# A change to a kernel

A Trainium2 kernel in Tile. Each change is traced through the code before it is run; then its result is given, and at the end why.

## The inputs

From the reference program:

~~~python
D_MODEL = 1024
BATCH = 1
SEQ = 512
DEPTH = 1
CHUNK = 64
N_META = 16
QBLK = 128
SB_HEADS = 8
SB_HEAD_DIM = D_MODEL // SB_HEADS
DF_HEADS = 8
DF_HEAD_DIM = D_MODEL // (2 * DF_HEADS)
SB_W = SB_HEADS * SB_HEAD_DIM
DF_QK_W = DF_HEADS * 2 * DF_HEAD_DIM
DF_V_W = DF_HEADS * 2 * DF_HEAD_DIM
IN_W = 3 * SB_W + 2 * DF_QK_W + DF_V_W
D_FF = -(-(8 * D_MODEL) // (3 * 256)) * 256
EPS = 1e-6
kernel_name = 'hybrid_stickbreak_diffattn_block'
_drawn_inputs = setup_inputs
def setup_inputs(seed: int = 0) -> dict:
    key = jax.random.key(seed)
    ks = jax.random.split(key, 20)
    f32 = jnp.float32
    nrm = lambda k, shape, scale: (jax.random.normal(k, shape, f32) * scale)
    gain = lambda k, shape: 1.0 + 0.05 * jax.random.normal(k, shape, f32)
    return {
        'x': jax.random.normal(ks[0], (BATCH, SEQ, D_MODEL), f32),
        'meta': nrm(ks[1], (N_META, D_MODEL), 1.0),
        'norm_mix_g': gain(ks[2], (DEPTH, D_MODEL)),
        'w_in': nrm(ks[3], (DEPTH, D_MODEL, IN_W), D_MODEL ** -0.5),
        'w_gate': nrm(ks[4], (DEPTH, D_MODEL, 2 * D_MODEL), D_MODEL ** -0.5),
        'b_gate': nrm(ks[5], (DEPTH, 2 * D_MODEL), 0.1),
        'lam_q1': nrm(ks[6], (DEPTH, DF_HEAD_DIM), 0.1),
        'lam_k1': nrm(ks[7], (DEPTH, DF_HEAD_DIM), 0.1),
        'lam_q2': nrm(ks[8], (DEPTH, DF_HEAD_DIM), 0.1),
        'lam_k2': nrm(ks[9], (DEPTH, DF_HEAD_DIM), 0.1),
        'subln_g': gain(ks[10], (DEPTH, 2 * DF_HEAD_DIM)),
        'w_br_sb': nrm(ks[11], (DEPTH, SB_W, D_MODEL), SB_W ** -0.5),
        'w_br_df': nrm(ks[12], (DEPTH, DF_V_W, D_MODEL), DF_V_W ** -0.5),
        'w_out': nrm(ks[13], (DEPTH, D_MODEL, D_MODEL), D_MODEL ** -0.5),
        'norm_ffn_g': gain(ks[14], (DEPTH, D_MODEL)),
        'w_ffn_gate': nrm(ks[15], (DEPTH, D_MODEL, D_FF), D_MODEL ** -0.5),
        'w_ffn_up': nrm(ks[16], (DEPTH, D_MODEL, D_FF), D_MODEL ** -0.5),
        'w_ffn_down': nrm(ks[17], (DEPTH, D_FF, D_MODEL), D_FF ** -0.5),
        'norm_final_g': gain(ks[18], (D_MODEL,)),
    }
def setup_inputs(seed=0):
    import zlib
    import numpy as np
    out = dict(_drawn_inputs(seed))
    spreads = {}
    factors = {'lam_q1': 172.336, 'lam_k2': 200.0, 'lam_k1': 8.0}
    for name, (base, spread) in spreads.items():
        noise = np.random.default_rng([zlib.crc32(name.encode()), seed]).standard_normal(out[name].shape)
        drawn = base * np.exp(spread * noise) if base else spread * noise
        out[name] = __import__('jax').numpy.asarray(drawn.astype(out[name].dtype))
    for name, factor in factors.items():
        out[name] = (out[name] * factor).astype(out[name].dtype)
    return out
~~~

## The kernel

This version passes the check below. Parts that the changes do not touch are left out, as marked.

~~~python
import math
from contextlib import ExitStack
import concourse.bass as bass
import concourse.tile as tile
from concourse import mybir
from concourse.masks import make_identity
from concourse._compat import with_exitstack
F32 = mybir.dt.float32
F32R = mybir.dt.float32r
BF16 = mybir.dt.bfloat16
AF = mybir.ActivationFunctionType
ALU = mybir.AluOpType
AX = mybir.AxisListType
P = 128
D = 1024
SEQ = 512
NM = 16
L = NM + SEQ
KT = D // P
# ... lines 20 to 23 left out
DFF = 2816
NFF = DFF // P
# ... lines 26 to 32 left out
STAGE, READY, START = 5, 3, 4
SEVEN = 2
@with_exitstack
def block_kernel(ctx: ExitStack, tc: tile.TileContext, x, meta, norm_mix_g, w_in, w_gate, b_gate,
                 lam_q1, lam_k1, lam_q2, lam_k2, subln_g, w_br_sb, w_br_df, w_out, norm_ffn_g,
                 w_ffn_gate, w_ffn_up, w_ffn_down, norm_final_g, out):
    nc = tc.nc
    PSUM = bass.MemoryType.PSUM
    w_in, w_gate, w_br_sb, w_br_df, w_out = (w[0].rearrange("(kt p) c -> p kt c", p=P) for w in (w_in, w_gate, w_br_sb, w_br_df, w_out))
    w_fg, w_fu, w_fd = (w[0].rearrange("(kt p) c -> p kt c", p=P) for w in (w_ffn_gate, w_ffn_up, w_ffn_down))
    const = ctx.enter_context(tc.tile_pool(name="const", bufs=1))
    wpool = ctx.enter_context(tc.tile_pool(name="wpool", bufs=4))
    xtp = ctx.enter_context(tc.tile_pool(name="xtp", bufs=1))
    small = ctx.enter_context(tc.tile_pool(name="small", bufs=4))
    ps_z = ctx.enter_context(tc.tile_pool(name="ps_z", bufs=2, space=PSUM))
    ps_mm = ctx.enter_context(tc.tile_pool(name="ps_mm", bufs=4, space=PSUM))
    def mm_tile():
        return ps_mm.tile([P, 512], F32, tag="mm", name="mm")
    def tr_tile():
        return ps_mm.tile([P, 512], F32, tag="mm", name="tr")
    def z_tile():
        return ps_z.tile([P, 2, 512], F32, tag="z", name="z")
    def use_table(name):
        tc.keep_in_program_order(nc.scalar.preload_act_table_set(name))
    LN_EXP = "natural_log_exp_and_others"
    use_table(LN_EXP)
    cast = {}
    def split(hi, lo, src, lo_eng=None, hi_copy=None):
# ... lines 61 to 66 stand in the diff
        stream.append((key, view, c0, 512, k0, k0 + 2))
    for h in range(NH):
        for i in (0, 1, 2) if h < SEVEN else (2, 1, 0):
            cols(("sb", h, i), w_in, i * D + h * P)
        if h > 2:
            rows(("y_sb", h - 3), w_br_sb, (h + 1) % 2 * 512, (h - 3) // 2 * 2)
    for h in range(NH):
        for i in range(3):
            cols(("df", h, i), w_in, (3 + i) * D + h * P)
        if h < 3:
            rows(("y_sb", h + 5), w_br_sb, (h + 1) % 2 * 512, (h + 5) // 2 * 2)
        else:
            rows(("y_df", h - 3), w_br_df, (h + 1) % 2 * 512, (h - 3) // 2 * 2)
    rows(("y_df", 5), w_br_df, 512, 4)
    cols(("gate", 0, 0), w_gate, 0)
    cols(("gate", 1, 0), w_gate, D)
    cols(("gate", 0, 1), w_gate, P)
    cols(("gate", 1, 1), w_gate, D + P)
    for i in range(2):
        rows(("y_df", 6 + i), w_br_df, i * 512, 6)
    for f in range(2, KT):
        for br in range(2):
            cols(("gate", br, f), w_gate, br * D + f * P)
# ... lines 90 to 101 stand in the diff
            ("a22", "t4", 0))
    for w, _, _ in DOWN:
        for k0 in DK:
            if w in raw_at:
                k, c0 = raw_at[w]
# ... lines 107 to 124 stand in the diff
    staged, loaded = [], {}
    fpools = {}
    ops = {}
    def sevens(key):
        return key[0] == "sb" and key[1] >= SEVEN
    def stage_one():
        n = len(staged)
        if n == len(stream):
            return False
        key, view, c0, cw, k0, k1 = stream[n]
        if n >= first_down + 3 and "slots" not in fpools:
            return False
        if key[0] == "fu" and key[1]:
            if "w" not in fpools:
                return False
            st = fpools["w"].tile([P, KT, P], F32, tag="wsu", bufs=2, name="wsu")
        elif sevens(key) and key[2] == 1:
            st = fpools["a"].tile([P, KT, P], F32, tag="wsu", name="wsu")
        else:
            slot = (n - first_down) % 7 - 3 if n >= first_down else -1
            if slot < 0:
                st = wpool.tile([P, 1024 // cw, cw], F32, tag="wst", bufs=3, name="wst")[:, 0:k1 - k0]
# ... lines 147 to 152 stand in the diff
    def stage(upto):
        while len(staged) < upto and stage_one():
            pass
    def parts(n):
        k, _, _, cw, k0, k1 = stream[n]
        loaded[k] = tuple(wpool.tile([P, 1024 // cw, cw], F32R, tag=t, name=t)[:, 0:k1 - k0] for t in ("wh", "wl"))
        return loaded[k]
    def generic(n):
        wh, wl = parts(n)
        split(wh, wl, staged[n], nc.gpsimd if n < 3 else None)
    K1, K2 = slice(0, 4), slice(4, 8)
    def chunk():
        return tuple(wpool.tile([P, KT, P], F32R, tag=t, name=t) for t in ("wh", "wl"))
    def c1(f, g, u, pool, bufs):
        wh, wl = chunk()
        split(wh, wl, g)
        ops[f, "a11"], ops[f, "a12"] = (wh[:, K1], wl[:, K1]), (wh[:, K2], wl[:, K2])
    def c2(f, g, u, pool, bufs):
        s = pool.tile([P, KT, P], F32, tag="s21", bufs=bufs, name="s21")
        nc.vector.tensor_tensor(s[:, K2], u[:, K1], u[:, K2], op=ALU.add)
        nc.vector.tensor_tensor(s[:, K1], s[:, K2], g[:, K1], op=ALU.add)
        wh, wl = chunk()
        split(wh, wl, s)
        ops[f, "s2"], ops[f, "s1"] = (wh[:, K1], wl[:, K1]), (wh[:, K2], wl[:, K2])
        ops[f, "s"] = s
    def c3(f, g, u, pool, bufs):
        nc.vector.tensor_tensor(u[:, K1], g[:, K1], u[:, K1], op=ALU.add)
        wh, wl = chunk()
        split(wh, wl, u)
        ops[f, "s3"], ops[f, "a22"] = (wh[:, K1], wl[:, K1]), (wh[:, K2], wl[:, K2])
    def c4(f, g, u, pool, bufs):
        s = ops[f, "s"]
        nc.vector.tensor_tensor(g[:, K2], s[:, K1], g[:, K2], op=ALU.add)
        wh, wl = chunk()
        split(wh[:, K1], wl[:, K1], g[:, K2])
        ops[f, "s4"] = wh[:, K1], wl[:, K1]
    prep, prep_at = [], {}
    for n in range(START, first_ffn):
        key = stream[n][0]
        fns = [] if sevens(key) else [generic]
        if sevens(key) and key[2] < 2:
            fns = [c1, c2, c3] if key[2] else [generic, c4]
        for fn in fns:
            prep_at[key if fn is generic else (fn, key[0:2])] = len(prep)
            prep.append((fn, n if fn is generic else key[0:2]))
    prepared = {"n": 0}
    def prepare(upto):
        for fn, f in prep[prepared["n"]:upto]:
            at = f if fn is generic else at_of[f + ((2,) if fn is c1 else (1,))]
            stage(at + STAGE - 1)
            if fn is generic:
                fn(f)
            else:
                u = at_of[f + (1,)]
                fn(f, staged[at_of[f + (2,)]], staged[u], fpools["a"], 1)
            prepared["n"] += 1
    def weights(key):
        at = at_of[key]
        if at < START:
            return loaded[key]
        if at >= first_ffn:
            return fpools["down"](key)
        prepare(prep_at[key] + (READY if at < at_of["df", 0, 0] else 2))
        return loaded[key]
    def mm3(ps, pairs, start=True, stop=True, skip=False):
        n = len(pairs)
        for i, (ah, al, bh, bl) in enumerate(pairs):
# ... lines 220 to 222 left out
    def proj(ps, w, act, tok, ks=(0, KT)):
        (wh, wl), (ah, al) = w, act
        mm3(ps, [(wh[:, k], wl[:, k], ah[:, k, tok], al[:, k, tok]) for k in range(*ks)], ks[0] == 0, ks[1] == KT)
    def halves(key, act, tok, evac, by_token=False):
# ... lines 227 to 239 left out
        def second():
            proj(cell["ps"], weights(key), act, tok, (4, KT))
# ... lines 242 to 245 left out
    xtp.tile([P, 48], F32, name="pad_x")
    xT_h = xtp.tile([P, KT, XP], F32R, tag="xT_h", name="xT_h")
    xT_l = xtp.tile([P, KT, XP], F32R, tag="xT_l", name="xT_l")
    xT = (xT_h, xT_l)
    ydram = ctx.enter_context(tc.tile_pool(name="ydram", bufs=1, space=bass.MemoryType.DRAM))
    y_count, y_out = [0], []
    tA = xtp.tile([P, 2, 2, 4, HL], F32R, tag="y_sb", name="tA")
    y_part = {n: [ydram.tile([P, SEQ], F32, name=f"{n}_{f}") for f in range(KT)] for n in ("y_sb", "y_df")}
    mid = ExitStack()
    opool = mid.enter_context(tc.tile_pool(name="opool", bufs=2))
# ... lines 256 to 265 left out
    stage(2)
    for t in range(2, NQ):
        nc.sync.dma_start(xs[:, t], xv[:, t])
    stage(4)
# ... lines 270 to 280 left out
    g_mix, g_ffn, bg = pcol[:, 0:8], pcol[:, 8:16], pcol[:, 16:32]
    def rstd(ss, n=1, scale=1.0 / D, more=None):
        v, r, u = (small.tile([P, n], F32, tag=f"rs_{c}{n}", name="rs", bufs=2 if n == 1 else 1) for c in "vru")
        nc.scalar.activation(r, ss, AF.Ln, scale=scale, bias=eps_t if more is None else more)
        nc.vector.tensor_scalar(v, ss, scale, EPS if more is None else more, op0=ALU.mult, op1=ALU.add)
        nc.scalar.activation(r, r, AF.Exp, scale=-0.5)
        def newton(steps=(0, 1, 2)):
            for i in steps:
                if i == 1:
                    nc.vector.tensor_scalar(u, u, -0.5, 1.5, op0=ALU.mult, op1=ALU.add)
                elif i == 2:
                    nc.vector.tensor_tensor(r, r, u, op=ALU.mult)
                elif n == 1:
# ... lines 294 to 302 left out
    ap_ = att.enter_context(tc.tile_pool(name="att", bufs=1))
# ... lines 304 to 317 left out
    def product(f, w, t, ps, start):
        (wh, wl), (th, tl) = ops[f, w], t
        mm3(ps, [(wh[:, k], wl[:, k], th[:, k], tl[:, k]) for k in range(4)], start, True, True)
    H1, H2 = slice(0, HL), slice(HL, L)
    xsum = {}
    def seven_units(f, vT, k_neg):
# ... lines 324 to 326 left out
        def run(w, t, i, start):
            prepare(prep_at[{"a": c1, "s": c2}[w[0]] if w in ("a11", "a12", "s1", "s2") else c4 if w == "s4" else c3, f] + READY)
            product(f, w, xsum[t], e[i], start)
        def u1():
            e.extend(mm_tile()[:, 0:HL] for _ in range(3))
            qq.extend((pair(), pair()))
            run("a11", "b11", 0, True)
            run("a12", "b21", 1, True)
            with tc.high_priority(offset=EVAC):
                nc.scalar.copy(qq[0][:, 0], e[0])
                nc.vector.tensor_tensor(vT[:, H1], e[1], qq[0][:, 0], op=ALU.add)
        def u2():
            run("s2", "t2", 0, False)
            with tc.high_priority(offset=EVAC):
                nc.scalar.copy(qq[0][:, 1], e[0])
            run("s1", "t1", 2, True)
        def u3():
            run("s3", "t3", 0, False)
            with tc.high_priority(offset=EVAC):
                nc.scalar.copy(qq[1][:, 0], e[0])
                nc.vector.scalar_tensor_tensor(qq[1][:, 1], e[2], -1.0, qq[1][:, 0], op0=ALU.mult, op1=ALU.subtract)
                k_neg(qq[1][:, 1], H2, 1.0)
        def u4():
            run("a22", "t4", 0, False)
            with tc.high_priority(offset=EVAC):
                k_neg(e[0], H1, -1.0)
            run("s4", "b22", 2, False)
            with tc.high_priority(offset=EVAC):
                nc.vector.tensor_tensor(vT[:, H2], e[2], qq[0][:, 1], op=ALU.add)
# ... lines 356 to 362 left out
    def sum_units():
        half = {"b11": (K1, H1), "b12": (K1, H2), "b21": (K2, H1), "b22": (K2, H2)}
        for n in ("b11", "b21", "b22"):
            xsum[n] = tuple(v[:, half[n][0], half[n][1]] for v in xT)
        for i, n in enumerate(("t1", "t2", "t3", "t4")):
            both = (tA, tB["t"])[i // 2]
            xsum[n] = both[:, 0, i % 2], both[:, 1, i % 2]
        sub, add = ALU.subtract, ALU.add
        def steps(ks):
            f = {n: opool.tile([P, 2, HL], F32, tag=f"sg{i % 2}", name="f_" + n) for i, n in enumerate(("t1", "t2", "t3", "t4"))}
            def whole(n, b):
                k, s = half[b]
                k = slice(k.start + ks.start, k.start + ks.stop)
                nc.vector.tensor_tensor(f[n], xT_h[:, k, s].bitcast(F32), xT_l[:, k, s].bitcast(F32), op=add)
            def cut(n, scale=1.0):
                th, tl = (v[:, ks] for v in xsum[n])
                nc.scalar.activation(th, f[n], AF.Copy, scale=scale)
                nc.vector.scalar_tensor_tensor(tl, f[n], scale, th.bitcast(F32), op0=ALU.mult, op1=sub)
            def s1():
                whole("t1", "b11")
                whole("t3", "b12")
                nc.vector.tensor_tensor(f["t1"], f["t1"], f["t3"], op=sub)
                whole("t2", "b22")
                nc.vector.tensor_tensor(f["t3"], f["t2"], f["t3"], op=sub)
                nc.vector.tensor_tensor(f["t2"], f["t1"], f["t2"], op=add)
            def s2():
                whole("t4", "b21")
                nc.vector.tensor_tensor(f["t4"], f["t2"], f["t4"], op=sub)
                cut("t2", -1.0)
                for n in ("t1", "t3", "t4"):
                    cut(n)
            return s1, s2
        return [u for ks in (slice(0, 2), slice(2, 4)) for u in steps(ks)]
    def v_units(key, d):
        vT = d["vT"] = ap_.tile([P, L], F32, tag="vT", bufs=1, name="vT")
        def turn():
# ... lines 399 to 406 left out
            nc.vector.tensor_tensor(vl, pv[:, 0:3], vh.bitcast(F32), op=ALU.subtract)
# ... lines 408 to 414 left out
    def attn_out(blocks, d, lo_rows, banks):
# ... lines 416 to 420 left out
        def turn(j, pt):
# ... lines 422 to 426 left out
            nc.vector.tensor_tensor(a_l[:, c], pt[:, 0:n], a_h[:, c].bitcast(F32), op=ALU.subtract)
        def turn_first():
            for j, pt in enumerate(banks()):
                turn(j, pt)
        def turn_rest():
            p2, pt = banks()
# ... lines 433 to 452 left out
    def sb_units(h):
# ... lines 454 to 459 left out
        def q_evac(ps):
            nc.scalar.activation(qh, ps, AF.Copy, scale=SB_SCALE)
            nc.vector.scalar_tensor_tensor(ql, ps, SB_SCALE, qh.bitcast(F32), op0=ALU.mult, op1=ALU.subtract)
        def k_evac(ps, s, scale):
            nc.scalar.activation(kh[:, s], ps, AF.Copy, scale=scale)
            nc.vector.scalar_tensor_tensor(kl[:, s], ps, scale, kh[:, s].bitcast(F32), op0=ALU.mult, op1=ALU.subtract)
# ... lines 466 to 468 left out
    def sb_head(h, d, o_h, o_l):
# ... lines 470 to 483 left out
        for z, n in ((zA, 416), (zB, HL)):
# ... lines 485 to 488 left out
            nc.scalar.activation(e, e, AF.Exp, scale=-1.0)
            nc.scalar.activation(e, e, AF.Ln, bias=1.0)
            nc.vector.scalar_tensor_tensor(s, zz, 0.0, e, op0=ALU.max, op1=ALU.add)
            sf = s.rearrange("p a b -> p (a b)")
            for a, b in (((0, 144), (144, 416), (416, 832)) if n == 416 else ((0, L),)):
                f = sf[:, a:b][:, ::-1]
                nc.vector.tensor_tensor_scan(f, f, f, 0.0, op0=ALU.add, op1=ALU.bypass)
            nc.vector.tensor_tensor(s, zz, s, op=ALU.subtract)
            nc.scalar.activation(s, s, AF.Exp)
            res.append(sf)
        base = ((0, 0), (0, 144), (0, 416), (1, 0))
        t1, t2, av = attn_out(lambda t, k0, k1: res[base[t][0]][:, base[t][1] + k0:base[t][1] + k1], d, 96,
                              lambda: (lambda z: (z[:, 0], z[:, 1]))(z_tile()))
        yield 4 if h + 1 < SEVEN else 5
        t1()
        yield 1
        t2()
# ... lines 506 to 508 left out
        nc.vector.tensor_tensor(o_l, ps, o_h.bitcast(F32), op=ALU.subtract)
    def df_units(h):
# ... lines 511 to 520 left out
        def q_evac(ps):
            for c in range(2):
                a, b = hs[c], hs[1 - c]
                nc.scalar.activation(q[c][a], ps[a], AF.Copy, scale=DF_SCALE)
                nc.vector.scalar_tensor_tensor(q[c][b], ps[a], DF_SCALE, q[c][a].bitcast(F32),
                                               op0=ALU.mult, op1=ALU.subtract)
        def k_evac(ps, s, scale):
            for c in range(2):
                a = hs[c]
                nc.scalar.activation(k[c][a, 0, s], ps[a], AF.Copy, scale=scale)
                nc.vector.scalar_tensor_tensor(k[c][a, 1, s], ps[a], scale, k[c][a, 0, s].bitcast(F32),
                                               op0=ALU.mult, op1=ALU.subtract)
# ... lines 533 to 537 left out
    def df_head(h, d, o_h, o_l):
# ... lines 539 to 548 left out
        def biased(t, c, zz, po, bb):
            nc.vector.tensor_tensor_reduce(po, zz, bb, scale=1.0, scalar=-3.0e38, op0=ALU.add, op1=ALU.max,
# ... lines 551 to 565 left out
        def maps(t):
# ... lines 567 to 571 left out
            with tc.high_priority(offset=EVAC):
# ... lines 573 to 576 left out
                nc.vector.scalar_tensor_tensor(pr[:, 0], pr[:, 1], rc[:, 1:2], pr[:, 0], op0=ALU.mult, op1=ALU.add)
# ... lines 578 to 580 left out
        if late:
            late.pop(0)()
# ... lines 583 to 588 left out
        t1, t2, av = attn_out(lambda t, k0, k1: prs[t][:, 0, k0:k1], d, 64, lambda: (tr_tile(), tr_tile()))
        yield 3 if h < NH - 1 else 2
        t1()
        yield 1
        t2()
        yield 1
        ps = av()
        of = ap_.tile([P, SEQ], F32, tag="of", name="of")
# ... lines 597 to 599 left out
        nc.scalar.copy(of, ps)
        eng = nc.gpsimd if h < NH - 1 else nc.vector
        eng.tensor_tensor(sq, of, of, op=ALU.mult)
        split(sqh, sql, sq, lo_eng=eng)
        def norm():
# ... lines 605 to 608 left out
            nc.scalar.activation(sq, sq, AF.Exp, scale=-0.5)
            nc.vector.scalar_tensor_tensor(sq, pv, var_max, sq, op0=ALU.is_le, op1=ALU.mult)
            nc.vector.tensor_tensor(of, of, sq, op=ALU.mult)
            nc.scalar.activation(o_h, of, AF.Copy, scale=g_sub)
            nc.vector.scalar_tensor_tensor(o_l, of, g_sub, o_h.bitcast(F32), op0=ALU.mult, op1=ALU.subtract)
        late.append(norm)
    def y_units(name, i, o):
        def unit(fs):
            wh, wl = weights((name, i))
            for f in fs:
                ps = mm_tile()
                cs = slice(f % 4 * P, (f % 4 + 1) * P)
                mm3(ps, [(wh[:, k, cs], wl[:, k, cs], o[0][:, k], o[1][:, k]) for k in range(2)])
                if y_out:
                    ys = y_out[0][:, y_count[0] % KT]
                elif y_count[0] % 2:
# ... lines 625 to 631 left out
                else:
                    nc.gpsimd.dma_start(y_part[name][f], ys, accum_op=ALU.add)
        f0 = i % 2 * 4
        return [lambda: unit((f0, f0 + 1)), lambda: unit((f0 + 2, f0 + 3))]
    def gate(br, f, dst, func):
        def evac(ps):
            nc.scalar.activation(dst, ps, func, bias=bg[:, br * 8 + f:br * 8 + f + 1])
# ... lines 639 to 644 left out
    def df_constants():
        nc.vector.tensor_scalar(g_sub, pcol[:, 32:33], 1.0 - LAM_INIT, None, op0=ALU.mult)
        lam4 = opool.tile([P, 4, 64], F32, tag="sg1", name="lam4")
        for i, v in enumerate((lam_q1, lam_k1, lam_q2, lam_k2)):
# ... lines 649 to 653 left out
        nc.vector.tensor_reduce(ls2, lp, axis=AX.X, op=ALU.add)
        nc.scalar.activation(ls2, ls2, AF.Exp)
        nc.vector.tensor_scalar(nlam, ls2[:, 1:2], ls2[:, 0:1], -LAM_INIT, op0=ALU.subtract, op1=ALU.add)
# ... lines 657 to 665 left out
    order.enter_context(tc.manual_schedule(engines={E.PE, E.DVE, E.Activation}))
    warm = ap_.tile([P, 512], BF16, tag="s21", name="warm")
# ... lines 668 to 673 left out
    def warm_up(n, to=ps_w, w=512):
        for i in range(n):
            nc.tensor.matmul(to[:, 0:w], lhsT=warm_w[i % 2], rhs=warm[:, 0:w], start=True, stop=True)
# ... lines 677 to 683 left out
    def squares(t, a, on_act):
        if a == 0:
            sums[t] = [small.tile([P, 1], F32, tag=f"ss{i}", name="ss", bufs=2) for i in range(2)]
        half, to = xs[:, t, a * 512:(a + 1) * 512], sums[t][a]
        if on_act:
            nc.scalar.activation(junk[0], half, AF.Square, accum_out=to)
        else:
            nc.vector.tensor_tensor_reduce(junk[1], half, half, scale=1.0, scalar=0.0, op0=ALU.mult, op1=ALU.add,
                                           accum_out=to)
        if a == 0:
            nc.vector.tensor_scalar(to, to, 1.0 / D, EPS, op0=ALU.mult, op1=ALU.add)
    def root(t):
        return rstd(sums[t][1], more=sums[t][0])
    def scale_x(t, a, r, on_act=False):
        half = xs[:, t, a * 512:(a + 1) * 512]
        if on_act:
            nc.scalar.activation(half, half, AF.Copy, scale=r)
        else:
            nc.vector.tensor_scalar(half, half, r, None, op0=ALU.mult)
    def turn_x(t):
        for k in range(KT):
            c = k // 4 * 256 + t % 2 * P
            nc.tensor.transpose(tb[k % 4][:, c:c + P], xs[:, t, k * P:(k + 1) * P], ident)
    def evac_x(half, k):
        cs = slice(NM + half * 256, NM + (half + 1) * 256)
        p = tb[k % 4][:, k // 4 * 256:(k // 4 + 1) * 256]
        nc.scalar.activation(xT_h[:, k, cs], p, AF.Copy, scale=g_mix[:, k:k + 1])
        nc.vector.scalar_tensor_tensor(xT_l[:, k, cs], p, g_mix[:, k:k + 1], xT_h[:, k, cs].bitcast(F32),
                                       op0=ALU.mult, op1=ALU.subtract)
    for n in range(START):
        parts(n)
    def split_part(n, a, b, hi=nc.scalar.copy, lo=nc.gpsimd.tensor_tensor):
        wh, wl = loaded[stream[n][0]]
        hi(wh[:, a:b], staged[n][:, a:b])
        lo(wl[:, a:b], staged[n][:, a:b], wh[:, a:b].bitcast(F32), op=ALU.subtract)
# ... lines 719 to 728 left out
    nc.vector.tensor_reduce(ssm, pm[:, 128:256].rearrange("p (m k) -> p m k", k=KT), axis=AX.X, op=ALU.add)
# ... lines 730 to 737 left out
    gm = ap_.tile([P, NM, KT], F32, tag="w2", name="gm")
    nc.gpsimd.tensor_tensor(gm, rm.unsqueeze(2).broadcast_to([P, NM, KT]), g_mix.unsqueeze(1).broadcast_to([P, NM, KT]),
# ... lines 740 to 754 left out
    nc.vector.tensor_tensor(gm, gm, pm[:, 0:P].rearrange("p (m k) -> p m k", k=KT), op=ALU.mult)
# ... lines 756 to 758 left out
    for k in range(6, KT):
        evac_x(0, k)
    units[0]()
    split(xT_h[:, :, 0:NM], xT_l[:, :, 0:NM], gm.rearrange("p m k -> p k m"))
# ... lines 763 to 780 left out
    for k in range(KT):
# ... lines 782 to 785 left out
    stage(5)
# ... lines 787 to 803 left out
    for br in range(2):
        name, head = (("y_sb", sb_head), ("y_df", df_head))[br]
        if br:
            nc.gpsimd.memset(a_s, 0.0)
            y_out.append(xtp.tile([P, KT, SEQ], F32, tag="y_sb", name="y_out"))
        for h in range(NH):
            if (br, h) == (0, 0):
                tB["t"] = opool.tile([P, 2, 2, 4, HL], F32R, tag="y_df", name="tB", bufs=1)
                sums = sum_units()
            if (br, h) == (0, 4):
                df_constants()
            if h % 2 == 0:
                o = [opool.tile([P, 2, SEQ], F32R, tag=t, name=t) for t in ("o_h", "o_l")]
            if h + 1 < NH:
                nd, units, turn = (sb_units, df_units)[br](h + 1)
            elif br == 0:
                nd, units, turn = df_units(0)
            else:
                units, turn = [], None
            more = todo.pop(0) if todo else []
            if turn is None:
                sg0 = [gate_tile(br) for br in range(2)]
                units = more + gate(0, 0, sg0[0], AF.Identity) + gate(1, 0, sg0[1], AF.Identity)
            else:
                units = units + more[0:1] + [turn] + more[1:]
            if (br, h) == (0, 0):
                for i, u in enumerate(sums):
                    units[i] = lambda a=units[i], b=u: (a(), b())
# ... lines 832 to 839 stand in the diff
            if h % 2:
                todo += [y_units(name, h - 1 + i, o) for i in range(2)]
    sg1 = [gate_tile(br) for br in range(2)]
    units = gate(0, 1, sg1[0], AF.Identity) + gate(1, 1, sg1[1], AF.Identity)
    units[0]()
    late.pop(0)()
    for u in units[1:]:
        u()
    for units in todo:
        for u in units:
            u()
    for sg in sg0 + sg1:
        nc.scalar.activation(sg, sg, AF.Sigmoid)
    att.close()
    mgp = mid.enter_context(tc.tile_pool(name="mgp", bufs=1))
    mg_h = mgp.tile([P, KT, SEQ], F32R, name="mg_h")
    mg_l = mgp.tile([P, KT, SEQ], F32R, name="mg_l")
    def y_back(f):
        got = []
        for name in ("y_sb", "y_df"):
            y = mgp.tile([P, SEQ], F32, tag=name, name=name, bufs=2)
            nc.sync.dma_start(y, y_part[name][f])
            got.append(y)
        return got
    ys = [y_back(f) for f in range(2)]
    for f in range(KT):
        sg = (sg0, sg1)[f] if f < 2 else [gate_tile(br) for br in range(2)]
        if f + 2 < KT:
            ys.append(y_back(f + 2))
        for br, y in enumerate(ys[f]):
# ... lines 870 to 875 stand in the diff
    use_table(LN_EXP)
    hres = xtp.tile([P, NQ, D], F32, tag="y_sb", name="hres")
    for t in range(NQ):
        nc.gpsimd.dma_start(hres[:, t], xv[:, t])
    ssq = [small.tile([P, 2], F32, tag=f"ssq{t}", bufs=2, name="ssq") for t in range(NQ)]
    def accumulate(pool, name, act, nk, half, tail, done, banks):
        if banks == "z":
            zt = [z_tile() for _ in range(2)]
            acc = [zt[t // 2][:, t % 2] for t in range(NQ)]
        else:
            acc = [mm_tile() for _ in range(NQ)]
        def step(k, t):
            ah, al = act(half, k)
            wh, wl = weights((name, half, k // 2 * 2))
            q = slice(t * P, (t + 1) * P)
            mm3(acc[t], [(ah[:, q], al[:, q], wh[:, k % 2], wl[:, k % 2])], k == 0, k == nk - 1)
        cs = slice(half * 512, (half + 1) * 512)
        for k in range(nk - tail):
            for t in range(NQ):
                step(k, t)
        for t in range(NQ):
            for k in range(nk - tail, nk):
                step(k, t)
            nc.vector.tensor_tensor(hres[:, t, cs], hres[:, t, cs], acc[t], op=ALU.add)
            sq = pool.tile([P, 512], F32, tag="y_sb", bufs=2, name="sq")
            s0, s1 = ssq[t][:, 0:1], ssq[t][:, 1:2]
            nc.scalar.activation(sq, hres[:, t, cs], AF.Square, accum_out=(s1 if half else s0))
            if half == 0:
                nc.vector.tensor_scalar(s0, s0, 1.0 / D, EPS, op0=ALU.mult, op1=ALU.add)
            done(t)
    hT_h, hT_l = (xtp.tile([P, NM + KT * SEQ], F32R, tag=t, name=n)[:, NM:].rearrange("p (k t) -> p k t", t=SEQ)
# ... lines 907 to 910 left out
    tp = tp_ctx.enter_context(tc.tile_pool(name="tp", bufs=1, side="right"))
    tsum = {n: tuple(tp.tile([P, 4, 256], F32R, name=f"{n}_{c}") for c in "hl") for n in ("t1", "t2", "t4")}
    tsum["t3"] = tuple(v[:, K1, T2] for v in hT)
    for n, k, t in (("b11", K1, T1), ("b21", K2, T1), ("b22", K2, T2)):
        tsum[n] = tuple(v[:, k, t] for v in hT)
    hn = opool.tile([P, NQ, D], F32, tag="y_df", name="hn", bufs=1)
    bf = [[opool.tile([P, 4, 256], F32, tag=t, name="bf") for _ in range(2)] for t in ("o_h", "o_l")]
    def normed(t):
        r = rstd(ssq[t][:, 1:2], more=ssq[t][:, 0:1])()
        nc.vector.tensor_scalar(hn[:, t], hres[:, t], r, None, op0=ALU.mult)
    def turned(tp_):
        cs = slice(tp_ * 256, (tp_ + 1) * 256)
        banks = [z_tile() for _ in range(2)]
        for k in range(0, KT, 2):
            pt = banks[k // 4][:, k // 2 % 2]
            for i in range(2):
                for t in range(2):
                    nc.tensor.transpose(pt[:, (2 * i + t) * P:(2 * i + t + 1) * P],
                                        hn[:, 2 * tp_ + t, (k + i) * P:(k + i + 1) * P], ident)
            for i in range(2):
                g = g_ffn[:, k + i:k + i + 1]
                p = pt[:, i * 256:(i + 1) * 256]
                nc.scalar.activation(hT_h[:, k + i, cs], p, AF.Copy, scale=g)
# ... lines 934 to 953 stand in the diff
        if t == 2:
            turned(0)
    def merged(half, k):
        return mg_h[:, k], mg_l[:, k]
    accumulate(mgp, "out", merged, KT, 0, 0, lambda t: None, "z")
    accumulate(mgp, "out", merged, KT, 1, 6, done, "mm")
    early = [mm_tile(), mm_tile()]
    for ps, key in zip(early, (("fg", 0), ("fu", 0))):
        proj(ps[:, 0:256], weights(key), hT, slice(0, 256))
    bank = {}
    def rows_of(f):
        return f, staged[at_of["fg", f]], staged[at_of["fu", f]] if len(staged) > at_of["fu", f] else None, fpools.get("w"), 2
    def first(f):
# ... lines 967 to 973 stand in the diff
        proj(ps[:, 256:512], weights(key), hT, slice(256, 512))
    block_sums()
    use_table("silu_and_others")
    mid.close()
    with tc.tile_pool(name="ffn", bufs=1) as fp:
        aT = fp.tile([P, NFF, SEQ], F32, name="aT")
        gF = fp.tile([P, D], F32, name="gF")
        nc.gpsimd.dma_start(gF, norm_final_g.rearrange("(o d) -> o d", o=1).broadcast_to([P, D]))
        inner = ExitStack()
        fw = inner.enter_context(tc.tile_pool(name="ffw", bufs=1))
        fpools["w"] = fw
        jobs = [(c1, 2), (c2, 1), (c3, 1), (c4, 1)]
        for f in range(2, NFF):
            jobs += [(c2, f), (c3, f)] + [(c1, f + 1)] * (f + 1 < NFF) + [(c4, f)]
        jobs += [(generic, n) for n in range(first_down, len(stream))]
# ... lines 989 to 994 stand in the diff
                    stage(f + 3)
                fn(*((f,) if fn is generic else rows_of(f)))
                if fn is c4:
                    stage(at_of["fu", f] + 6)
            made["n"] = max(made["n"], upto)
        def at_job(fn, f):
            return jobs.index((fn, f))
        def quarter(name, bufs=2):
            return fw.tile([P, 256], F32, tag=name, bufs=bufs, name=name)
        def first_out(f):
            e1, e2 = bank[f]
            sg = fw.tile([P, SEQ], F32, tag="sg", bufs=2, name="sg")
            bank[f] = e1, e2, z_tile()[:, 0, 0:256], sg
            with tc.high_priority(offset=EVAC):
                q1 = quarter("q1")
                nc.scalar.copy(q1, e1)
                nc.vector.tensor_tensor(sg[:, T1], e2, q1, op=ALU.add)
            nc.scalar.activation(sg[:, T1], sg[:, T1], AF.Silu)
        def second(f):
            e1, e2, e3, sg = bank[f]
            qx, qy = quarter("qx"), quarter("qy")
            product(f, "s2", tsum["t2"], e1, False)
            with tc.high_priority(offset=EVAC):
                nc.scalar.copy(qx, e1)
            ready(at_job(c3, f) + 2)
            product(f, "s1", tsum["t1"], e3, True)
            product(f, "s3", tsum["t3"], e1, False)
            with tc.high_priority(offset=EVAC):
                nc.scalar.copy(qy, e1)
                nc.vector.tensor_tensor(qy, e3, qy, op=ALU.add)
            return qx, qy
        def third(f, qx, qy):
            e1, e2, e3, sg = bank[f]
            product(f, "a22", tsum["t4"], e1, False)
            with tc.high_priority(offset=EVAC):
                nc.vector.scalar_tensor_tensor(aT[:, f, T1], e1, -1.0, sg[:, T1], op0=ALU.mult, op1=ALU.mult)
            product(f, "s4", tsum["b22"], e3, False)
            with tc.high_priority(offset=EVAC):
                nc.vector.tensor_tensor(sg[:, T2], e3, qx, op=ALU.add)
# ... lines 1034 to 1043 left out
        order_of = [(w, b, e, k0) for w, b, e in DOWN for k0 in DK]
        pair = {"b11": (0, T1), "b21": (NK, T1), "b22": (NK, T2), "t1": (0, T1), "t3": (0, T2), "t4": (NK, T1)}
        part = {}
        def block(b, k0):
            n = min(2, NK - k0)
            if b == "t2":
                return part["t2"][:, k0:k0 + n]
            k, cs = pair[b]
            return aT[:, k + k0:k + k0 + n, cs]
        def act_parts(upto):
            for i in range(len(acts), min(len(order_of), upto)):
                _, b, _, k0 = order_of[i]
                n = min(2, NK - k0)
                pool, tag, bufs = ((dw, "da", 4), (fw, ("wsu", "s21")[i % 2], 2))[i % 8 < 4]
                a = pool.tile([P, 2, 2, 256], F32R, tag=tag, bufs=bufs, name="da")
                src, sign = block(b, k0), -1.0 if b == "t2" else 1.0
                nc.scalar.activation(a[:, 0, 0:n], src, AF.Copy, scale=sign)
                nc.vector.scalar_tensor_tensor(a[:, 1, 0:n], src, sign, a[:, 0, 0:n].bitcast(F32), op0=ALU.mult, op1=ALU.subtract)
                acts.append(a)
        def token_sum(name, k0):
            b11, b12, b21, b22 = block("t1", k0), block("t3", k0), block("b21", k0), block("b22", k0)
            to, x, y, op = {"t1": (b11, b11, b12, ALU.subtract), "t2": (block("t2", k0), b11, b22, ALU.add),
                            "t3": (b12, b22, b12, ALU.subtract), "t4": (b21, block("t2", k0), b21, ALU.subtract)}[name]
            nc.vector.tensor_tensor(to, x, y, op=op)
        for f in range(1, NFF):
            ready(at_job(c2, f) + 3)
            rest = second(f)
            if 1 < f < NFF - 1:
                ready(at_job(c1, f + 1) + 2)
                first(f + 1)
                first_out(f + 1)
            if f == NFF - 1:
                act_parts(3)
            third(f, *rest)
# ... lines 1078 to 1083 stand in the diff
            ready(jobs.index((generic, at_of[key])) + READY)
            stage(at_of[key] + READY + 6)
            return loaded[key]
        fpools["down"] = down_weights
        fpools["slots"] = xtp.tile([P, NM + KT * SEQ], F32, tag="xT_l", name="slots")[:, NM:].rearrange(
            "p (a b c) -> p a b c", a=4, b=2)
        part["t2"] = xtp.tile([P, NM + KT * SEQ], F32, tag="xT_h", name="t2f")[:, NM:NM + NK * 256].rearrange(
            "p (k t) -> p k t", t=256)
        ov = out[0].rearrange("(t p) d -> p t d", p=P)
        def finish(t):
            r = rstd(ssq[t][:, 1:2], more=ssq[t][:, 0:1])()
            o = outs[t]
            nc.vector.tensor_scalar(o[:, 0:512], o[:, 0:512], r, None, op0=ALU.mult)
            nc.sync.dma_start(ov[:, t, 0:512], o[:, 0:512])
            nc.scalar.activation(o[:, 512:D], o[:, 512:D], AF.Copy, scale=r)
            nc.sync.dma_start(ov[:, t, 512:D], o[:, 512:D])
        outs = {}
        ssq = [small.tile([P, 2], F32, tag=f"ssq{t}", bufs=2, name="ssq") for t in range(NQ)]
        D1, D2 = slice(0, 512), slice(512, D)
        def to_res(t, cs, ps, op):
            nc.vector.tensor_tensor(hres[:, t, cs], hres[:, t, cs], ps, op=op)
        def summed(t, cs):
            sq = dw.tile([P, 512], F32, tag="y_sb", bufs=2, name="sq")[:, 0:cs.stop - cs.start]
            s0, s1 = ssq[t][:, 0:1], ssq[t][:, 1:2]
            nc.scalar.activation(sq, hres[:, t, cs], AF.Square, accum_out=(s1 if cs.start else s0))
            if cs.start == 0:
                nc.vector.tensor_scalar(s0, s0, 1.0 / D, EPS, op0=ALU.mult, op1=ALU.add)
            elif cs.stop < D:
                nc.vector.scalar_tensor_tensor(s0, s1, 1.0 / D, s0, op0=ALU.mult, op1=ALU.add)
# ... lines 1113 to 1120 left out
        add, sub = ALU.add, ALU.subtract
        todo = [(n, k0) for n in ("t1", "t2", "t3", "t4") for k0 in DK]
        def step(i, j, t, c0=0, c1=512, start=False, stop=False):
            w, b, e, k0 = order_of[i]
            act_parts(i + 3)
            wh, wl = weights(("down", w, k0))
            a, q = acts[i], slice(t * P, (t + 1) * P)
            ps = extra if c0 else acc[e][t]
            mm3(ps[:, c0:c1], [(a[:, 0, j, q], a[:, 1, j, q], wh[:, j, c0:c1], wl[:, j, c0:c1])], start, stop, True)
        fresh = {0: 0, 1: 1, 2: 2}
        for ph, (w, b, e) in enumerate(DOWN):
            i0 = ph * len(DK)
            steps = [(i0 + k // 2, k % 2) for k in range(NK)]
            tail = 6 if ph == 6 else 3
            first_k = (lambda k: k == 0) if fresh[e] == ph else (lambda k: False)
            for k in range(0, NK - tail, 2):
                i = i0 + k // 2
                while todo and len(todo) > 24 - i / 1.55:
                    token_sum(*todo.pop(0))
                for t in range(2):
                    for j in range(min(2, NK - tail - k)):
# ... lines 1142 to 1146 left out
            for t in range(2):
                for c0, c1 in ((0, 256), (256, 512)) if ph == 6 and t else ((0, 512),):
                    for k, (i, j) in enumerate(steps[NK - tail:]):
                        if t == 0 and j == 0:
                            while todo and len(todo) > 24 - i / 1.55:
                                token_sum(*todo.pop(0))
                        step(i, j, t, c0, c1, stop=k == tail - 1)
                    ps = extra if c0 else acc[e][t]
                    cs = slice(512 + c0, 512 + c1)
                    if w == "a12":
                        to_res(t, D1, acc[0][t], add)
                        to_res(t, D1, ps, add)
                        summed(t, D1)
                    elif w == "s1":
                        to_res(2 + t, D2, ps, sub)
                    elif w == "s2":
                        to_res(2 + t, D1, ps, add)
                    elif w == "s4":
                        to_res(2 + t, D1, ps, add)
                        summed(2 + t, D1)
                    elif w == "s3":
                        with tc.high_priority(offset=EVAC):
                            to_res(2 + t, D2, ps, sub)
                            if t:
                                to_res(t, slice(768, D), ps[:, 256:512], sub)
# ... lines 1172 to 1174 left out
                    elif w == "a22":
                        to_res(t, cs, ps[:, c0:c1], sub)
                        summed(t, cs)
                        gained(t, cs)
                        if c1 == 512:
# ... lines 1180 to 1184 left out
def kernel(**inputs):
# ... lines 1186 to 1192 left out
    for name in _INS:
        a = _np.ascontiguousarray(inputs[name])
        arrays[f"in_{name}_dram"] = a
        args.append(nc.dram_tensor(f"in_{name}_dram", a.shape, _mybir.dt.from_np(a.dtype), kind="ExternalInput").ap())
    for i, (shape, dtype) in enumerate(_OUTS):
        dt = _mybir.dt.from_np(_np.dtype(dtype))
        args.append(nc.dram_tensor(f"out_{i}_dram", shape, dt, kind="ExternalOutput").ap())
# ... lines 1200 to 1204 left out
~~~

## The check

Each version is built for the chip and then run in the instruction-level simulator with its race detector on. The run must end, and the outputs must be finite and agree with the reference within bounds. A version can fail by a data race, a semaphore race, a deadlock, NaN or inf, wrong values, a read of memory that it has not written, or a refusal by the build. The simulator fills memory that was never written with NaN and refuses most reads of bytes that still belong to an earlier tile. Tile gives a tile its slot at its first write; tiles of one tag take their slots in the order in which the code first writes them, while other ready work may be reordered; a deadlock over slots is found when the kernel is built.

## Change 1, to the kernel above

~~~diff
--- before.py
+++ after.py
@@ -61,6 +61,7 @@
         cast["last"] = (hi_copy or nc.scalar.copy)(hi, src)
         (lo_eng or nc.vector).tensor_tensor(lo, src, hi.bitcast(F32), op=ALU.subtract)
     stream = []
+    sums_dram = ctx.enter_context(tc.tile_pool(name="sums_dram", bufs=1, space=bass.MemoryType.DRAM))
     def cols(key, view, c0):
         stream.append((key, view, c0, P, 0, KT))
     def rows(key, view, c0, k0):
@@ -90,12 +91,17 @@
     for half in range(2):
         for k0 in range(0, KT, 2):
             rows(("out", half, k0), w_out, half * 512, k0)
+    ff_sum = {n: sums_dram.tile([P, 8, 512], F32, name=f"ff_{n}") for n in ("s21", "s34")}
     for f in range(NFF):
         cols(("fg", f), w_fg, f * P)
-        cols(("fu", f), w_fu, f * P)
+        if 0 < f < 5:
+            cols(("fb", f), ff_sum["s21"], (f - 1) * P)
+            stream.append((("fc", f), [(ff_sum["s34"], (f - 1) * P, 0, 4), (w_fu, f * P, 4, 8)], 0, P, 0, KT))
+            stream.append((("fd", f), ff_sum["s34"], (f - 1) * P, P, 4, KT))
+        else:
+            cols(("fu", f), w_fu, f * P)
     NK = NFF // 2
     DK = range(0, NK, 2)
-    sums_dram = ctx.enter_context(tc.tile_pool(name="sums_dram", bufs=1, space=bass.MemoryType.DRAM))
     w_sum = {(n, k0): sums_dram.tile([P, 2, 512], F32, name=f"d{n}_{k0}") for n in ("s1", "s2", "s3", "s4") for k0 in DK}
     raw_at = {"a11": (0, 0), "a12": (NK, 0), "a21": (0, 512), "a22": (NK, 512)}
     DOWN = (("a11", "b11", 0), ("a12", "b21", 1), ("s1", "t1", 2), ("s2", "t2", 0), ("s4", "b22", 2), ("s3", "t3", 0),
@@ -107,18 +113,33 @@
                 stream.append((("down", w, k0), w_fd, c0, 512, k + k0, k + min(k0 + 2, NK)))
             else:
                 stream.append((("down", w, k0), w_sum[w, k0], 0, 512, 0, min(2, NK - k0)))
+    def summed_in(dst, src, add):
+        kw = dict(accum_op=ALU.add, max_dma_last_dim=2048) if add else {}
+        paced = mybir.DependencyInfo(mybir.DependencyClass.Sync, mybir.DependencyReason.DATA)
+        tc.add_manual_dep(nc.gpsimd.dma_start(dst, src, **kw).ins, cast["last"].ins.name, paced)
+    def sum_jobs(raw, kept, ks):
+        return [lambda to=to, of=of, k0=k0, i=i: summed_in(kept(to, k0), (raw if of[0] == "a" else kept)(of, k0), i > 3)
+                for i, (to, of) in enumerate((("s1", "a21"), ("s2", "a11"), ("s3", "a21"), ("s4", "a12"),
+                                              ("s1", "a22"), ("s3", "a11"), ("s2", "s1"), ("s4", "s2")))
+                for k0 in ks]
     def raw_down(w, k0):
         k, c0 = raw_at[w]
         return w_fd[:, k + k0:k + min(k0 + 2, NK), c0:c0 + 512]
-    def sum_job(to, of, k0, add):
-        src = raw_down(of, k0) if of in raw_at else w_sum[of, k0][:, 0:min(2, NK - k0)]
-        dst = w_sum[to, k0][:, 0:min(2, NK - k0)]
-        kw = dict(accum_op=ALU.add, max_dma_last_dim=2048) if add else {}
-        paced = mybir.DependencyInfo(mybir.DependencyClass.Sync, mybir.DependencyReason.DATA)
-        tc.add_manual_dep(nc.gpsimd.dma_start(dst, src, **kw).ins, cast["last"].ins.name, paced)
-    background = [(to, of, k0, i > 3) for i, (to, of) in enumerate(
-        (("s1", "a21"), ("s2", "a11"), ("s3", "a21"), ("s4", "a12"), ("s1", "a22"), ("s3", "a11"), ("s2", "s1"), ("s4", "s2")))
-        for k0 in DK]
+    SUM8 = {"s2": ("s21", 0), "s1": ("s21", 4), "s3": ("s34", 0), "s4": ("s34", 4)}
+    def raw_ff(w, k0):
+        v, k = {"a11": (w_fg, 0), "a12": (w_fg, 4), "a21": (w_fu, 0), "a22": (w_fu, 4)}[w]
+        return v[:, k + k0:k + k0 + 2, P:P + 512]
+    def kept_ff(w, k0):
+        n, k = SUM8[w]
+        return ff_sum[n][:, k + k0:k + k0 + 2]
+    ff_jobs = sum_jobs(raw_ff, kept_ff, (0, 2))
+    background = sum_jobs(raw_down, lambda w, k0: w_sum[w, k0][:, 0:min(2, NK - k0)], DK)
+    background = background[:-len(DK) * 8] + ff_jobs + background[-len(DK) * 8:]
+    ticks = [0]
+    def tick(every=2):
+        ticks[0] += 1
+        if background and ticks[0] % every == 0:
+            background.pop(0)()
     at_of = {c[0]: n for n, c in enumerate(stream)}
     first_ffn = at_of["fg", 1]
     first_down = at_of["down", "a11", 0]
@@ -147,6 +168,10 @@
             else:
                 st = fpools["slots"][:, slot, 0:k1 - k0]
         staged.append(st)
+        if isinstance(view, list):
+            for v, c, a, b in view:
+                nc.sync.dma_start(st[:, a:b], v[:, a:b, c:c + cw])
+            return True
         for a, b in ((0, 4), (4, 8)) if n < 2 else ((0, k1 - k0),):
             nc.sync.dma_start(st[:, a:b], view[:, k0 + a:k0 + b, c0:c0 + cw])
         return True
@@ -832,8 +857,7 @@
             for n in head(h, d, o[0][:, h % 2], o[1][:, h % 2]):
                 for _ in range(min(n, len(units))):
                     units.pop(0)()
-                    if background:
-                        sum_job(*background.pop(0))
+                    tick()
             for u in units:
                 u()
             d = nd
@@ -870,6 +894,7 @@
             if f > 1:
                 for u in gate(br, f, sg[br], AF.Sigmoid):
                     u()
+                    tick()
             nc.gpsimd.tensor_tensor(sg[br], sg[br], y, op=ALU.mult)
         nc.vector.tensor_tensor(sg[0], sg[0], sg[1], op=ALU.add)
         split(mg_h[:, f], mg_l[:, f], sg[0])
@@ -934,20 +959,22 @@
                 nc.vector.scalar_tensor_tensor(hT_l[:, k + i, cs], p, g, hT_h[:, k + i, cs].bitcast(F32),
                                                op0=ALU.mult, op1=ALU.subtract)
         for k in range(KT):
-            nc.scalar.activation(bf[k // 4][tp_][:, k % 4], banks[k // 4][:, k // 2 % 2, k % 2 * 256:(k % 2 + 1) * 256],
-                                 AF.Copy, scale=g_ffn[:, k:k + 1])
+            p = banks[k // 4][:, k // 2 % 2, k % 2 * 256:(k % 2 + 1) * 256]
+            if tp_ == 0:
+                nc.scalar.activation(bf[k // 4][0][:, k % 4], p, AF.Copy, scale=g_ffn[:, k:k + 1])
+            else:
+                x, y = (bf[0][0], bf[0][1]) if k < 4 else (bf[0][1], bf[1][1])
+                nc.vector.scalar_tensor_tensor(y[:, k % 4], p, g_ffn[:, k:k + 1], x[:, k % 4], op0=ALU.mult, op1=ALU.subtract)
     def block_sums():
         (b11, b12), (b21, b22) = bf
         sub, add = ALU.subtract, ALU.add
-        nc.vector.tensor_tensor(b11, b11, b12, op=sub)
-        split(*tsum["t1"], b11)
-        nc.vector.tensor_tensor(b12, b22, b12, op=sub)
-        nc.vector.tensor_tensor(b22, b11, b22, op=add)
-        th, tl = tsum["t2"]
-        nc.scalar.activation(th, b22, AF.Copy, scale=-1.0)
-        nc.vector.scalar_tensor_tensor(tl, b22, -1.0, th.bitcast(F32), op0=ALU.mult, op1=sub)
+        for n, v in (("t1", b12), ("t2", b22)):
+            th, tl = tsum[n]
+            nc.scalar.activation(th, v, AF.Copy, scale=-1.0)
+            nc.vector.scalar_tensor_tensor(tl, v, -1.0, th.bitcast(F32), op0=ALU.mult, op1=sub)
+        nc.vector.tensor_tensor(b11, b22, b11, op=sub)
         nc.vector.tensor_tensor(b21, b22, b21, op=sub)
-        for n, v in (("t3", b12), ("t4", b21)):
+        for n, v in (("t3", b11), ("t4", b21)):
             split(*tsum[n], v)
     def done(t):
         normed(t)
@@ -967,7 +994,16 @@
         bank[f] = [mm_tile()[:, 0:256], mm_tile()[:, 0:256]]
         product(f, "a11", tsum["b11"], bank[f][0], True)
         product(f, "a12", tsum["b21"], bank[f][1], True)
-    c1(*rows_of(1))
+    FIRST = {c1: ("fg", ("a11", "a12")), c2: ("fb", ("s2", "s1")), c3: ("fc", ("s3", "a22")), c4: ("fd", ("s4",))}
+    def made_of(fn, f):
+        name, ws = FIRST[fn]
+        n = at_of[name, f]
+        stage(n + STAGE - 1)
+        generic(n)
+        wh, wl = loaded[name, f]
+        for w, k in zip(ws, (K1, K2)):
+            ops[f, w] = wh[:, k], wl[:, k]
+    made_of(c1, 1)
     turned(1)
     first(1)
     for ps, key in zip(early, (("fg", 0), ("fu", 0))):
@@ -989,6 +1025,9 @@
         made = {"n": 0}
         def ready(upto):
             for fn, f in jobs[made["n"]:upto]:
+                if fn is not generic and f < 5:
+                    made_of(fn, f)
+                    continue
                 if fn is not generic:
                     stage(at_of["fu", f] + 1)
                 else:
@@ -1078,6 +1117,9 @@
             if f == NFF - 1:
                 use_table(LN_EXP)
             ready(at_job(c4, f) + 2)
+            tick(1)
+            tick(1)
+        assert not background
         tp_ctx.close()
         dw = inner.enter_context(tc.tile_pool(name="dw", bufs=1, reuse_waits="tile"))
         def down_weights(key):
~~~

### Trace

1. The hunks in order.
- `sums_dram` is opened earlier; same DRAM pool.
- New DRAM tiles `ff_sum["s21"]`, `["s34"]`, [128, 8, 512] fp32; for f = 1..4 the stream holds fg, fb, fc, fd in place of fg, fu.
- `sum_job` becomes closures; 16 `ff_jobs` join `background`; `tick` paces them.
- `stage_one` takes a list view: two DMAs into one `wst` tile.
- Head loop and gate loop call `tick()`, every second call pops a job.
- `turned`: for `tp_ == 1` VectorE writes differences into `bf` from PSUM.
- `block_sums` rewritten.
- `made_of` replaces c1..c4 for f < 5; tags `wst`, `wh`, `wl`.
- FFN loop ticks twice per f; `assert not background`.

2. List order. NK = 11, DK = 0, 2, ..., 10, six values, so `background` has 48 jobs. `[:-len(DK) * 8]` is `[:-48]`, empty. The list is 16 ff jobs, then 48 down jobs: 64.

3. Pops in the head loop. Is the sixteenth ff job traced before its first read? That needs 32 ticks. The passing code popped once per unit and had no assert. Printed yields per sb head include 4 or 5 and 1; per df head 3 or 2, 1, 1; further yields are left out. Over 16 heads this is about 88 + 1 from sb (4+1, 6×(5+1), capped by the unit count) less the cap: correcting the sum, sb gives up to 5 + 7×6 = 47 and df up to 7×5 + 4 = 39, about 86. The unit counts are left out, but 32 ticks needs only two per head. The ff jobs are all traced well before `made_of(c1, 1)`, whose `stage(n + 4)` first reaches ("fb", 1).

4. Earlier staging of fb. `weights(("fu", 0))` calls `prepare`, with `stage(at + 4)`. Positions: fu0 = m, fg1 = m+1, fb1 = m+2, fc1 = m+3; `stage(m+4)` loads up to fc1. This lies in the out-projection phase, after all heads, so the writers precede the reads in program order and Tile tracks them as DRAM pool tiles.

5. The assert. The FFN loop runs f = 1..21 with two `tick(1)`: up to 42 pops. So 22 pops, 44 ticks, are needed earlier. The gate loop adds 6×2 gates times at least one unit, 12 or more ticks; the heads need 32 more. The printed yields of step 3 cover that. Down sums are first staged behind `n >= first_down + 3 and "slots" not in fpools`; the first six down entries are raw a11, and `slots` is set after the assert. Every sum job is traced before a `w_sum` read.

6. Weight sums. Jobs run i-major: s1 = a21 + a22, s3 = a21 + a11, s2 = a11 + s1, s4 = a12 + s2. The old code: `s[:, K2] = u[K1] + u[K2]` is s1; `s[:, K1] = s1 + g[K1]` is s2; s3 = g[K1] + u[K1]; s4 = s2 + g[K2]. These match with a11 = fg k 0:4, a12 = fg 4:8, a21 = fu 0:4, a22 = fu 4:8. Columns `P:P + 512` are f = 1..4, read at `(f - 1) * P`. With k0 in (0, 2) all eight rows of both tiles get a plain copy (i ≤ 3) before an accumulate. The job ("s2","s1") reads rows 4:8 and adds into rows 0:4 of the same tile, disjoint ranges. The accumulates are on `nc.gpsimd`, the queue that the Trainium skill, DMA: Bandwidth & Descriptors, names for accumulation; ordering against the earlier DMA comes from the tile dependency, not the queue.

7. Operand mapping. fb: K1 = s2, K2 = s1, as `SUM8`. fc: rows 0:4 from s34 (s3), rows 4:8 from `w_fu` (a22); `key[0] == "fu"` is false, so `st` is `wst` [128, 8, 128], both halves written. fd: k0 = 4, k1 = 8, `st[:, 0:4]` gets s34 rows 4:8, s4; `parts` slices 0:4, `zip` takes only K1. All fit.

8. Token sums. Old: t1 = b11 − b12; t3 = b22 − b12; t2 = −(t1 + b22); t4 = (b11 − b12 + b22) − b21. New: bf[0][1] = B12 − B11 =: X (k < 4); bf[1][1] = B22 − X = B11 − B12 + B22 =: Y, read after X is written, `x[:, k % 4]` matching. t1 = −X and t2 = −Y agree. `b11 = Y − B11 = B22 − B12` is t3; `b21 = Y − B21` is t4. `bf[0][0]`, `bf[1][0]` are written by `turned(0)` at t == 2. One PSUM tensor input per instruction, SBUF input from partition 0. Two tiles per tag in a two-slot pool, written in order. The VectorE and ScalarE reads of one z bank fall under Tile's bank tracking. `tsum["t3"]` aliases `hT[:, K1, T2]`, written after the `early` projections as before.

9. Job order against stream order. jobs = c1 2, c2 1, c3 1, c4 1, then c2 2, c3 2, c1 3, c4 2, ... The stream is fg1 (n), fb1, fc1, fd1, fg2 (n+4), fb2, fc2, fd2, fg3. `wst` has `bufs=3`. The first job is `made_of(c1, 2)`: `stage(n+4+4)` loads through fd2, then `generic(n+4)` splits fg2. Its staging tile is the fourth `wst` tile after fg1: fb1, fc1, fd1, fg2.

10. Slots by hand. fg1 takes slot A, released after its split. fb1 takes B, fc1 C, fd1 A. fg2 is written next in tag order and needs one of B, C, A released. B is released by the split of fb1, which writes `wh`, `wl` tiles. The code writes the `wh` tile of fg2 (job 0) before that of fb1 (job 1), and tiles of one tag are first written in code order. So the split of fb1 waits for the split of fg2; that waits for the DMA into fg2's staging tile; that waits for a `wst` slot, held by fb1, fc1, fd1, all split later in code order. The cycle is closed by printed lines. In the passing version fu1 and fu2 went to tag `wsu`, so fg2 followed fg1 directly in `wst`.

11. Can anything break it? `jobs` is unchanged and begins `(c1, 2)`; `ready` walks from index 0. No `made_of` for fb1 is called before it. The lines 1034 to 1043 are left out; whatever `ready` bound they pass, job 0 comes first. fb1, fc1, fd1 have n < `first_down`, so slot is −1 and all use `wst`. `prep` stops at `first_ffn`, so `generic` does not split them earlier.

12. The same shape recurs: c1 3 precedes c4 2, but fd2 and fg3 are adjacent and two slots suffice there. The f ≥ 5 path needs `fpools["w"]`, set before `ready`.

13. Weighing. Arithmetic, DRAM ordering and the assert hold. The `wst`/`wh` cycle of step 10 holds on every schedule and should be found when the kernel is built, before any run. Forecast: deadlock.

Verdict before the run: it deadlocks (chance of passing: 7 in 100).

### Result

The version deadlocked.

~~~text
DeadlockException: Deadlock detected!
Tile slots_9685 (needed by I-9696, InstDMACopy from kernel.py::176) is waiting for a slot of tag 'xT_l' of pool 'xtp' (bufs=1); all of that tag's slots are held by hT_l_6479.
Tile wst_7060 (needed by I-7061, InstDMACopy from kernel.py::176) is waiting for a slot of tag 'wst' (without tag= or offset=, a tile's tag is its name) of pool 'wpool' (bufs=3); all of that tag's slots are held by wst_6690, wst_6852, wst_6907.
Tile wsu_7627 (needed by I-7628, InstDMACopy from kernel.py::176) is waiting for a slot of tag 'wsu' (without tag= or offset=, a tile's tag is its name) of pool 'ffw' (bufs=2); all of that tag's slots are held by wsu_7444, wsu_7573.
If the tiles on a line above must be live at the same time, raise bufs= for their tag or give some of them another tag.
  line 1242, in kernel: with _tile.TileContext(nc) as tc:
~~~

## Trying a fix

Step 10 found it: wst_7060 is the staging tile of fg2, and wst_6690, wst_6852 and wst_6907 are fb1, fc1 and fd1, in bufs=3. The stream must follow the order of `jobs`, through fg5 and fd4 too; the other waits follow.

~~~diff
--- before.py
+++ after.py
@@ -94,8 +94,13 @@
     ff_sum = {n: sums_dram.tile([P, 8, 512], F32, name=f"ff_{n}") for n in ("s21", "s34")}
     for f in range(NFF):
-        cols(("fg", f), w_fg, f * P)
+        if not 1 < f < 6:
+            cols(("fg", f), w_fg, f * P)
         if 0 < f < 5:
+            if f == 1:
+                cols(("fg", 2), w_fg, 2 * P)
             cols(("fb", f), ff_sum["s21"], (f - 1) * P)
             stream.append((("fc", f), [(ff_sum["s34"], (f - 1) * P, 0, 4), (w_fu, f * P, 4, 8)], 0, P, 0, KT))
+            if f > 1:
+                cols(("fg", f + 1), w_fg, (f + 1) * P)
             stream.append((("fd", f), ff_sum["s34"], (f - 1) * P, P, 4, KT))
         else:
~~~

The stream becomes fg1, fg2, fb1, fc1, fd1, fb2, fc2, fg3, fd2 and so on to fg5, fd4, fu5, which is the job order, so each new `wst` tile waits only for an earlier split. At the handover fg5, fd4 and fg6 fill exactly three slots, and the split of fd4 needs none of them freed. Operand tiles keep their order. The risk left is a value or race fault that the deadlock hid, or a left-out line that assumes the old positions. Chance of passing: 83 in 100.

The patched version passed the check.

The pass confirms that the reordered stream builds and that the whole change agrees with the reference in the simulator; the patched version was not run on a chip. For the check, the patch cures the fault and keeps every part of the change. The cause's "must follow the order of `jobs`, through fg5 and fd4 too" is too strong: only fg2 is shown to need its move. For fc2, fd2 and fg3, and likewise up to fg5, three slots suffice, and no run tested those swaps alone.

## Why change 1 failed

The stream order and the job order disagreed. The deciding rule is the check's own: a tile gets its slot at its first write, and tiles of one tag are first written in code order. At most `bufs` - 1 staging tiles of the tag may therefore stand in the stream before a tile that is split ahead of them.

The same `jobs` and `bufs=3` stand in the passing kernel; what the change altered is which stream entries take a `wst` slot.

On a chip. The build stops while the instructions are being ordered, so no program exists and nothing reaches a chip.

The trace in hindsight. The forecast was right. Steps 9 and 10 decided it. Step 12 stands: fd2 and fg3 are adjacent in the stream, and two slots do suffice. Step 3 is false in "about 88 + 1 from sb", taken back there (its 47 for sb and 39 for df count only the printed yields), and in "whose `stage(n + 4)` first reaches ("fb", 1)": step 4 itself has `prepare` stage fb1 earlier. Step 4 names the wrong call: `weights(("fg", 0))` already prepares fu0 through its `2`, so fc1 is staged there; its conclusion stands. Steps 3 and 5 rested on unit counts that are left out; step 11 holds whatever the left-out `ready` calls pass. Reaching scheduling shows the assert held. The patch changes only the stream order, so its pass supports steps 6 to 8 in the simulator.

To carry over. When a change adds entries to a prefetch stream that stages through one tag, lay the staging order beside the consuming order. For each tile, count the tiles of its tag that are staged before it but can be released only after it is consumed, as here, where the `wh` and `wl` tiles keep the splits in code order: if they fill `bufs`, the build deadlocks.
